# Four-layer trunk with attention, gated convolution and gated linear recurrence

A Trainium2 kernel in Tile, and a series of changes to it. Each change is traced through the code, then its result is given.

The kernel runs four layers, `KINDS = ["A", "B", "C", "A"]`, over 256 prompt tokens and 64 sample tokens held as 16 feature tiles. Each weight step is split into a high and a low float32r part and multiplied into `mm` PSUM tiles, and generator jobs on the lanes of `L` evacuate these tiles and carry attention, convolution or recurrence forward. `Pool` counts the slots of each tag, and a job yields until the slots it needs are free. In layer C, `gla` works one head at a time: scores in `sm` PSUM tiles are masked or copied into `at` and `ats`, and `norm` normalises and transposes the result into `on`. Tile places the semaphores between dependent instructions, `tc.keep_in_program_order` fixes the order of the matmuls issued through `T`, and a last pass turns the summed squares into the final scale.

## The inputs

The reference program's inputs, by name, type and shape:

~~~text
x_prompt: float32 [1, 256, 2048]
x_sample: float32 [8, 8, 2048]
cache_k: float32 [2, 8, 128, 4, 64]
cache_v: float32 [2, 8, 128, 4, 64]
state_conv: float32 [1, 8, 2, 2048]
state_hgrn: float32 [1, 8, 16, 128, 128]
ln_g: float32 [4, 2048]
final_g: float32 [2048]
a_w_in: float32 [2, 2048, 4608]
a_w_out: float32 [2, 2048, 2048]
a_sinks: float32 [2, 32]
b_w_in: float32 [1, 2048, 8192]
b_conv_w: float32 [1, 3, 2048]
b_w_out: float32 [1, 2048, 2048]
c_w_in: float32 [1, 2048, 8192]
c_norm_g: float32 [1, 128]
c_w_out: float32 [1, 2048, 2048]
c_lb_logits: float32 [4, 2048]
~~~

## The kernel

This version passes the check below. Parts that the changes do not touch are left out, as marked.

~~~python
from collections import deque
from contextlib import ExitStack
import numpy as np
import concourse.bass as bass
from concourse import mybir
F = mybir.dt.float32
R = mybir.dt.float32r
I32 = mybir.dt.int32
ACTF = mybir.ActivationFunctionType
ALU = mybir.AluOpType
AX = mybir.AxisListType
D = 2048
NM = 16
TP = 256
NB = 8
TS = 8
NTOK = TP + NB * TS
KINDS = ["A", "B", "C", "A"]
EPS = 1e-6
BIG = 1.0e30
PV_LN, PV_FIN, PV_CONV, PV_LB, PV_NG = 0, 64, 80, 128, 192
PV_SINK, PV_SSINK, PV_W = 193, 257, 261
LA_MASK, LA_SMASK, LA_C, LA_S, LA_PM, LA_W, LA_KV, LA_BD = 0, 384, 648, 968, 1288, 1292, 1292, 1548
LC_CM, LC_CMS, LC_SC, LC_BM, LC_BU, LC_ATS, LC_W, LC_AT, LC_ATZ, LC_END = 0, 128, 192, 512, 516, 524, 652, 652, 1164, 1420
LW = 1932
class Pool:
    def __init__(self, pool, tag, cap, words):
        self.pool, self.tag, self.cap, self.words, self.used, self.n = pool, tag, cap, words, 0, 0
    def ok(self, n=1):
        return self.used + n <= self.cap
    def get(self, shape, dtype=F):
        assert self.ok(), self.tag
        size = 1
        for s in shape[1:]:
            size *= s
        assert size <= self.words, (self.tag, shape)
        self.used += 1
        self.n += 1
        flat = self.pool.tile([128, self.words], dtype, tag=self.tag, name=f"{self.tag}_{self.n}")
        ap = flat[0:shape[0], 0:size]
        if len(shape) > 2:
            names = "abcde"[: len(shape) - 1]
            ap = ap.rearrange(
                f"p ({' '.join(names)}) -> p {' '.join(names)}", **{n: s for n, s in zip(names, shape[1:])}
            )
        return ap
    def free(self, n=1):
        self.used -= n
        assert self.used >= 0
# ... lines 50 to 55 left out
    def add(self, lane, gen):
        self.q[lane].append(gen)
    def pump(self):
        self.now += 1
        assert self.now < 100000, "the lanes wait for each other"
        for n in self.q:
            while self.at[n] <= self.now:
                if self.cur[n] is None:
                    if not self.q[n]:
                        break
                    self.cur[n] = self.q[n].popleft()
                try:
                    d = next(self.cur[n])
                    self.at[n] = self.now + d
                except StopIteration:
                    self.cur[n] = None
    def idle(self):
        return all(c is None for c in self.cur.values()) and not any(self.q.values())
RESERVE = 8
NORM_A = ((0, 0),)
Y = {"spt": 9, "spv": 7, "qk": 5, "pt": 9, "pv": 6, "nrm": 16}
def trunk_kernel(ctx, tc, ins, outs):
    nc = tc.nc
    M, V, A, G, SP = nc.tensor, nc.vector, nc.scalar, nc.gpsimd, nc.sync
    class T:
        @staticmethod
        def matmul(**kw):
            return tc.keep_in_program_order(M.matmul(**kw))
        @staticmethod
        def transpose(**kw):
            return tc.keep_in_program_order(M.transpose(**kw))
    def pool(name, bufs, **kw):
        return ctx.enter_context(tc.tile_pool(name=name, bufs=bufs, **kw))
# ... lines 89 to 102 left out
    L = Lanes(["evac", "att0", "att1", "smp", "gpr", "s0l", "gla", "nrm", "zy"])
    ident = const.tile([128, 128], F, name="ident")
    ones = const.tile([128, 128], F, name="ones")
    pv = const.tile([128, PV_W], F, name="pv")
    lbA = const.tile([128, NM], F, name="lbA")
    lbB = const.tile([128, NM], F, name="lbB")
    nghalf = const.tile([128, 1], F, name="nghalf")
    rb = const.tile([128, NTOK], F, name="rb")
    nsink = const.tile([128, PV_W - PV_SINK], F, name="nsink")
    acc = const.tile([128, NTOK], F, name="acc")
    qzs = const.tile([128, 2, 128], F, name="qzs")
    scv = const.tile([128, NM, 2 * NB], F, name="scv")
    xs_dram = [dram.tile([128, NM, NTOK], F, name=f"xs{i}") for i in range(2)]
# ... lines 116 to 127 left out
    def w_dma(to):
        while wstate["dma"] < min(to, npieces):
# ... lines 130 to 133 left out
            wstate["dma"] += 1
    def w_split(to, pin=lambda i: i):
        while wstate["split"] < min(to, npieces):
            i = wstate["split"]
# ... lines 138 to 146 left out
    def run_step(getx, evac):
# ... lines 148 to 178 left out
        L.add("evac", evac(ps))
    def pin(ins):
        return tc.keep_in_program_order(ins)
    pinned = {}
    def run_first():
        ps = [[mm.get([128, NTOK]) for _ in range(2)] for _ in range(2)]
        rt, wt = {}, {}
        def load(s, kq, a, b):
            if (s, kq) not in rt:
                rt[s, kq] = raw.get([128, 4, 256])
            pin(SP.dma_start(out=rt[s, kq][:, a:b],
                             in_=wsrc[s][kq].rearrange("p (k c) -> p k c", k=4)[:, a:b]))
        def load_x(p, o):
            pin(SP.dma_start(out=xt[p][:, o], in_=ins["xT"][:, 2 * p + o.start:2 * p + o.stop, :]))
        def split(s, kq, a, b):
            if s == 0:
                if (0, kq) not in wt:
                    wt[0, kq] = whp.get([128, 4, 256], R), wlp.get([128, 4, 256], R)
                h, l = (t[:, a:b] for t in wt[0, kq])
            else:
                if (1, kq, a // 2) not in wt:
                    wt[1, kq, a // 2] = dyn.get([128, 2, 256], R), dyn.get([128, 2, 256], R)
                h, l = (t[:, a % 2:a % 2 + b - a] for t in wt[1, kq, a // 2])
            src = rt[s, kq][:, a:b]
            pinned["act"] = pin(A.activation(out=h, in_=src, func=ACTF.Copy))
            pin(V.tensor_tensor(out=l, in0=src, in1=h.bitcast(F), op=ALU.subtract))
            if b == 4:
                raw.free()
        def tile_h(m):
            x = xt[m // 2][:, m % 2, :]
            g = pv[:, PV_LN + m:PV_LN + m + 1]
            h, l = hp.get([128, NTOK], R), hp.get([128, NTOK], R)
            pin(A.activation(out=h, in_=x, func=ACTF.Copy, scale=g))
            pin(V.scalar_tensor_tensor(out=l, in0=x, scalar=g, in1=h.bitcast(F), op0=ALU.mult, op1=ALU.subtract))
            hH[m], hL[m] = h, l
        def squares(p):
            if p == 0:
                sq.append(dyn.get([128, 2, NTOK]))
                t = sq[0]
            else:
                t = dyn.get([128, 2, NTOK])
            pinned["act"] = pin(A.activation(out=t, in_=xt[p], func=ACTF.Square))
            if p:
                pin(V.tensor_tensor(out=sq[0], in0=sq[0], in1=t, op=ALU.add))
                dyn.free()
            del xt[p]
            xo.free()
        def products(k, steps=(0, 1)):
            for s in steps:
                for o in range(2):
                    c = slice(o * 128, (o + 1) * 128)
                    if s == 0:
                        a, b = (t[:, k % 4, c] for t in wt[0, k // 4])
                    else:
                        a, b = (t[:, k % 2, c] for t in wt[1, k // 4, k % 4 // 2])
                    T.matmul(out=ps[s][o], lhsT=a, rhs=hH[k], start=(k == 0), stop=False)
                    T.matmul(out=ps[s][o], lhsT=a, rhs=hL[k], start=False, stop=False)
                    T.matmul(out=ps[s][o], lhsT=b, rhs=hH[k], start=False, stop=(k == 15))
                if s == 0 and k % 4 == 3:
                    whp.free()
                    wlp.free()
                if s == 1 and k % 2:
                    dyn.free(2)
        sq = []
        load_x(0, slice(0, 1))
        load(0, 0, 0, 2)
        load_x(0, slice(1, 2))
        load(1, 0, 0, 2)
        load_x(1, slice(0, 2))
        load(0, 0, 2, 4)
        load(1, 0, 2, 4)
        load_x(2, slice(0, 2))
        load(0, 1, 0, 4)
        load_x(3, slice(0, 2))
        load(1, 1, 0, 4)
        for p in (4, 5, 6, 7):
            load_x(p, slice(0, 2))
        pin(SP.dma_start(out=pv[:, 64:PV_W], in_=ins["pv"][:, 64:PV_W]))
        pin(SP.dma_start(out=ident, in_=ins["ident"]))
        for k in range(2):
            tile_h(k)
            split(0, 0, k, k + 1)
            split(1, 0, k, k + 1)
        for k in range(16):
            if k % 2 == 0 and k < 14:
                j = k + 2
                split(0, j // 4, j % 4, j % 4 + 2)
                tile_h(j)
                split(1, j // 4, j % 4, j % 4 + 2)
                tile_h(j + 1)
                if j % 4 == 2 and j < 8:
                    load(0, j // 4 + 2, 0, 4)
                    load(1, j // 4 + 2, 0, 4)
                squares(k // 2)
            if k < 14:
# ... lines 274 to 279 left out
        w_dma(9)
        w_split(9, pin)
        outs01 = []
        def out(s):
            for o in range(2):
                t = wk.get([128, NTOK])
                pin(A.activation(out=t, in_=ps[s][o], func=ACTF.Copy))
                mm.free()
                outs01.append(t)
# ... lines 289 to 292 left out
        out(1)
        pin(V.tensor_tensor(out=acc, in0=sq[0][:, 0, :], in1=sq[0][:, 1, :], op=ALU.add))
        dyn.free()
        return outs01[0:2], outs01[2:4]
    def wait(p, n=1):
        while not p.ok(n):
            yield 1
    def rsqrt(x, out, t, scratch_engine=None):
        V.tensor_scalar(out=out.bitcast(I32), in0=x.bitcast(I32), scalar1=1, scalar2=None,
                        op0=ALU.arith_shift_right)
        V.tensor_scalar(out=out.bitcast(I32), in0=out.bitcast(I32), scalar1=-1, scalar2=0x5F3759DF,
                        op0=ALU.mult, op1=ALU.add)
        V.tensor_scalar(out=x, in0=x, scalar1=-0.5, scalar2=None, op0=ALU.mult)
        for _ in range(3):
            V.tensor_tensor(out=t, in0=out, in1=out, op=ALU.mult)
            V.tensor_tensor(out=t, in0=t, in1=x, op=ALU.mult)
            V.scalar_tensor_tensor(out=out, in0=t, scalar=1.5, in1=out, op0=ALU.add, op1=ALU.mult)
# ... lines 310 to 312 left out
    def get_h(k):
        return (hH[k], hL[k]) if k in hH else None
    def get_y(k):
        return (yH[k // 2][:, k % 2, :], yL[k // 2][:, k % 2, :]) if (k in ydone) else None
# ... lines 317 to 336 left out
    def r_job(ticks=3):
        yield ticks
        yield from wait(sm)
        yield from wait(wk, 2)
        ps = sm.get([128, NTOK])
        T.matmul(out=ps, lhsT=ones, rhs=acc, start=True, stop=True)
        ms, t = wk.get([128, NTOK]), wk.get([128, NTOK])
        V.tensor_scalar(out=ms, in0=ps, scalar1=1.0 / D, scalar2=EPS, op0=ALU.mult, op1=ALU.add)
        sm.free()
        rsqrt(ms, rb, t)
        wk.free(2)
    def split_y(p, o, y):
        A.activation(out=yH[p][:, o, :], in_=y, func=ACTF.Copy)
        V.tensor_tensor(out=yL[p][:, o, :], in0=y, in1=yH[p][:, o, :].bitcast(F), op=ALU.subtract)
        ydone.add(2 * p + o)
    def evacuate(ps, words=NTOK):
        w = [wk.get([128, words]) for _ in range(2)]
        for o in range(2):
            V.tensor_tensor(out=w[o][:, 0:NTOK], in0=ps[o], in1=rb, op=ALU.mult)
            mm.free()
        return w
    def gate(w):
        t = wk.get([128, NTOK])
        A.activation(out=t, in_=w, func=ACTF.Tanh, scale=0.5)
        V.scalar_tensor_tensor(out=w, in0=t, scalar=1.0, in1=w, op0=ALU.add, op1=ALU.mult)
        wk.free()
# ... lines 363 to 365 left out
        def job(ps):
            while p not in xt:
                yield 1
            for o in range(2):
                if not last:
                    yield from wait(hp, 2)
                yield from wait(wk)
                V.tensor_tensor(out=xt[p][:, o, :], in0=xt[p][:, o, :], in1=ps[o], op=ALU.add)
                mm.free()
                if not last:
                    make_h(p, li + 1, o)
                if not last or p < 7:
                    add_sq(p, o)
                else:
                    t = wk.get([128, NTOK])
                    sq_last.append(t)
                    A.activation(out=t, in_=xt[p][:, o, :], func=ACTF.Square)
                if last:
                    m = 2 * p + o
                    A.activation(out=xt[p][:, o, :], in_=xt[p][:, o, :], func=ACTF.Copy,
                                 scale=pv[:, PV_FIN + m:PV_FIN + m + 1])
            if p == 7:
                for k in range(8):
                    del yH[k], yL[k]
                ydone.clear()
                dyn.free(16)
            if spill:
                L.add("smp", x_spill(p, 0 if KINDS[li + 1] == "C" else 1))
# ... lines 394 to 399 left out
    def x_back(p, src):
        yield 3
        yield from wait(xo)
        xt[p] = xo.get([128, 2, NTOK])
        SP.dma_start(out=xt[p], in_=src[:, 2 * p:2 * p + 2, :])
    def layer_a(li):
# ... lines 406 to 424 left out
        def prep():
            if j == 0:
                V.tensor_scalar(out=nsink, in0=pv[:, PV_SINK:PV_W], scalar1=-1.0, scalar2=None, op0=ALU.mult)
            V.tensor_tensor(out=rc, in0=rc, in1=rb, op=ALU.mult)
            V.tensor_tensor(out=rs, in0=rs, in1=rb, op=ALU.mult)
            yield 0
# ... lines 431 to 480 left out
        def q_evac(pr, gp):
            def job(ps):
                yield from wait(dyn, 11)
                qd = [dyn.get([128, 2, TP], R) for _ in range(2)]
                ql = dyn.get([128, 2, TP], R)
                for o in range(2):
                    yield from wait(wk, 2)
                    a = rope(ps[o])
                    for kv in range(2):
                        own, other = slice(64 * kv, 64 * kv + 64), slice(64 - 64 * kv, 128 - 64 * kv)
                        A.activation(out=qd[kv][own, o, :], in_=a[own, 0:TP], func=ACTF.Copy)
                        G.tensor_copy(out=qd[kv][other, o, :], in_=a[own, 0:TP])
                        V.tensor_tensor(out=ql[own, o, :], in0=a[own, 0:TP], in1=qd[kv][own, o, :].bitcast(F),
                                        op=ALU.subtract)
                    G.tensor_copy(out=qs[:, pr, 2 * gp + o, :], in_=a[:, TP:NTOK])
                    wk.free()
                L.add(f"att{gp % 2}", att_unit(pr, gp, qd, ql))
                if gp == 3:
                    L.add("smp", smp_job(pr))
            return job
        def att_unit(pr, gp, qd, ql):
# ... lines 502 to 504 left out
            P = {}
            blocks = (slice(0, 128), slice(128, 384))
            for o in range(2):
# ... lines 508 to 512 left out
                S = [[Sa[:, kv, :], Sb[:, kv, :]] for kv in range(2)]
# ... lines 514 to 548 left out
            for kv in range(2):
                yield from wait(dyn, 3)
                ph, pl, p1 = (dyn.get([128, 2, 2, 128], R) for _ in range(3))
                parts[kv] = (ph, pl, p1)
# ... lines 553 to 567 left out
            yield Y["pv"]
            yield from wait(xo)
            u = 4 * pr + gp
            o_sb = xo.get([128, 2, TP])
            yield from wait(dyn)
            t = dyn.get([128, 2, 2, 128])
            for kv in range(2):
# ... lines 575 to 592 left out
        def smp_job(pr):
            while not (kdone[0] and vdone[0]):
                yield 1
            for hb in range(2):
# ... lines 597 to 617 left out
                for b2 in range(2):
                    yield from wait(sm)
                    yield from wait(wk)
                    yield from wait(tiny, 3)
                    b0 = 4 * hb + 2 * b2
                    S = sm.get([128, 272])
# ... lines 624 to 688 left out
        def z_evac(pr, gp):
            def job(ps):
                yield from wait(wk, 2)
                ws = evacuate(ps)
                for o in range(2):
                    yield from wait(wk)
                    gate(ws[o])
                while zout[0] >= 3:
                    yield 1
                zout[0] += 1
                L.add("zy", z_mult(4 * pr + gp, pr, gp, ws))
            return job
        def z_mult(u, pr, gp, ws):
            while u not in ot or not sdone[pr]:
                yield 1
            while not dyn.ok(2 if adone[0] == 8 else 9):
                yield 1
            yH[u], yL[u] = dyn.get([128, 2, NTOK], R), dyn.get([128, 2, NTOK], R)
            for o in range(2):
                w = ws[o]
                V.scalar_tensor_tensor(out=w[:, 0:TP], in0=w[:, 0:TP], scalar=0.5, in1=ot[u][:, o, :],
                                       op0=ALU.mult, op1=ALU.mult)
                V.scalar_tensor_tensor(out=w[:, TP:NTOK], in0=w[:, TP:NTOK], scalar=0.5,
                                       in1=qs[:, pr, 2 * gp + o, :], op0=ALU.mult, op1=ALU.mult)
                split_y(u, o, w)
                wk.free()
            del ot[u]
            xo.free()
            zout[0] -= 1
            if u == 7:
                kHLdone()
            L.add("smp", x_back(u, ins["xT"] if li == 0 else xs_dram[1]))
# ... lines 721 to 744 left out
    def layer_b(li):
        UW = 2 + TP + NB * (TS + 2)
        rb2 = []
        def prep():
            yield from wait(wk)
            rb2.append(wk.get([128, NTOK]))
            V.tensor_tensor(out=rb2[0], in0=rb, in1=rb, op=ALU.mult)
# ... lines 752 to 755 left out
        def b_pair(p):
# ... lines 757 to 763 left out
            def x_evac(ps):
                for o in range(2):
# ... lines 766 to 771 left out
                    V.tensor_tensor(out=u[:, 2:TP + 2], in0=ps[o][:, 0:TP], in1=c[:, 0:TP], op=ALU.mult)
                    V.tensor_tensor(out=samples(u)[:, :, 2:TS + 2], in0=by_b(ps[o]), in1=by_b(c), op=ALU.mult)
                    mm.free()
                    wk.free()
# ... lines 776 to 782 left out
                    G.tensor_copy(out=ucp[:, m, 2:18].rearrange("p (b t) -> p b t", b=NB),
                                  in_=samples(u)[:, :, TS:TS + 2])
                    wk.free()
            def b_evac(ps):
                for o in range(2):
# ... lines 788 to 791 left out
                    G.tensor_tensor(out=b[:, 0:TP], in0=b[:, 0:TP], in1=cv[:, 0:TP], op=ALU.mult)
                    G.tensor_tensor(out=by_b(b), in0=by_b(b), in1=samples(cv)[:, :, 0:TS], op=ALU.mult)
                    wk.free()
                    st[o] = b
            def z_evac(ps):
                yield from wait(wk, 2)
                ws = evacuate(ps)
                yield from wait(dyn, 2)
                yH[p], yL[p] = dyn.get([128, 2, NTOK], R), dyn.get([128, 2, NTOK], R)
                for o in range(2):
                    w = ws[o]
                    yield from wait(wk)
                    gate(w)
                    V.scalar_tensor_tensor(out=w, in0=w, scalar=0.5, in1=st[o], op0=ALU.mult, op1=ALU.mult)
                    split_y(p, o, w)
                    wk.free(2)
                if p == 7:
                    yield 4
                    SP.dma_start(out=outs["conv"], in_=ucp)
                    wk.free(2)
            return c_evac, x_evac, b_evac, z_evac
        ucp = wk.get([128, NM, 18])
        L.add("evac", prep())
        for p in range(8):
            for e in b_pair(p):
                run_step(get_h, e)
        free_h()
        for p in range(8):
            run_step(get_y, out_evac(p, li))
    def layer_c(li):
        lc = lcp.get([128, LW])
        SP.dma_start(out=lc[:, 0:LC_W], in_=ins["const_c"])
        G.memset(lc[:, LC_AT:LC_END], 0.0)
        atts = [lc[:, LC_AT + 256 * i:LC_AT + 256 * i + 256].rearrange("p (u t) -> p u t", u=2) for i in range(2)]
        attss = [lc[:, LC_ATZ + 128 * i:LC_ATZ + 128 * i + 128] for i in range(2)]
        G.memset(qzs, 0.0)
        cmask = lc[:, LC_CM:LC_CM + 128].bitcast(I32)
        cmask_s = lc[0:64, LC_CMS:LC_CMS + 64].bitcast(I32)
        keep = lc[:, LC_SC:LC_SC + NTOK]
        bmask = lc[:, LC_BM:LC_BM + 4]
        umask = lc[:, LC_BU:LC_BU + NB]
        s0 = {}
        qs0 = {}
        on = {}
        done = set()
        def prep():
            yield from wait(wk, 2)
            e, t = wk.get([128, 4, NM]), wk.get([128, NM])
            lg = pv[:, PV_LB:PV_LB + 64].rearrange("p (l m) -> p l m", l=4)
            V.tensor_tensor(out=t, in0=lg[:, 0, :], in1=lg[:, 1, :], op=ALU.max)
            V.tensor_tensor(out=t, in0=t, in1=lg[:, 2, :], op=ALU.max)
            V.tensor_tensor(out=t, in0=t, in1=lg[:, 3, :], op=ALU.max)
            for i in range(4):
                V.tensor_tensor(out=e[:, i, :], in0=lg[:, i, :], in1=t, op=ALU.subtract)
            A.activation(out=e, in_=e, func=ACTF.Exp)
            V.tensor_tensor(out=t, in0=e[:, 0, :], in1=e[:, 1, :], op=ALU.add)
            V.tensor_tensor(out=t, in0=t, in1=e[:, 2, :], op=ALU.add)
            V.tensor_tensor(out=t, in0=t, in1=e[:, 3, :], op=ALU.add)
            V.reciprocal(out=t, in_=t)
            V.tensor_tensor(out=lbA, in0=e[:, 1, :], in1=e[:, 2, :], op=ALU.add)
            V.tensor_tensor(out=lbA, in0=lbA, in1=t, op=ALU.mult)
            V.tensor_scalar(out=lbB, in0=lbA, scalar1=-0.5, scalar2=0.5, op0=ALU.mult, op1=ALU.add)
            V.tensor_scalar(out=lbA, in0=lbA, scalar1=0.5, scalar2=0.5, op0=ALU.mult, op1=ALU.add)
            V.tensor_scalar(out=nghalf, in0=pv[:, PV_NG:PV_NG + 1], scalar1=0.5, scalar2=None, op0=ALU.mult)
            wk.free(2)
        def chunks(t, c):
            return t[:, 0:TP].rearrange("p (u c t) -> p u c t", u=2, c=4)[:, :, c, :]
        def c_pair(p):
            st = {}
            def load_s0(h):
                yield from wait(bg)
                s0[h] = bg.get([128, NB, 128])
                SP.dma_start(out=s0[h], in_=ins["s0"][h].rearrange("k b v -> k (b v)").rearrange(
                    "k (b v) -> k b v", b=NB))
            def q_evac(ps):
                L.add("smp", load_s0(2 * p))
                L.add("smp", load_s0(2 * p + 1))
                yield from wait(wk, 3)
                ws = evacuate(ps)
                for o in range(2):
                    yield from wait(wk)
                    gate(ws[o])
                    st["q", o] = ws[o]
            def f_evac(ps):
                yield from wait(wk, 5)
                ws = evacuate(ps, NTOK + NB * TS)
                for o in range(2):
                    h = 2 * p + o
                    yield from wait(wk, 3)
                    q, kz, f = st["q", o], ws[o], ws[o][:, 0:NTOK]
                    G.memset(kz[:, NTOK:], 0.0)
                    f1, d, P = wk.get([128, NTOK]), wk.get([128, NTOK]), wk.get([128, NTOK])
                    A.activation(out=f, in_=f, func=ACTF.Tanh, scale=0.5)
                    V.tensor_scalar(out=f, in0=f, scalar1=lbB[:, h:h + 1], scalar2=lbA[:, h:h + 1], op0=ALU.mult,
                                    op1=ALU.add)
                    G.tensor_tensor(out=f1, in0=f, in1=keep, op=ALU.mult)
                    G.tensor_tensor(out=d, in0=f, in1=f1, op=ALU.subtract)
                    V.tensor_tensor_scan(out=P, data0=f1, data1=d, initial=0.0, op0=ALU.mult, op1=ALU.add)
                    wk.free(2)
                    ki = f
                    V.tensor_scalar(out=ki, in0=f, scalar1=-1.0, scalar2=1.0, op0=ALU.mult, op1=ALU.add)
                    rP = wk.get([128, NTOK])
                    V.reciprocal(out=rP, in_=P)
                    V.tensor_tensor(out=ki, in0=ki, in1=rP, op=ALU.mult)
                    wk.free()
                    V.scalar_tensor_tensor(out=q, in0=q, scalar=0.5, in1=P, op0=ALU.mult, op1=ALU.mult)
                    st["k", o] = (kz, P)
            def i_evac(ps):
                yield from wait(wk, 2)
                ws = evacuate(ps, NTOK + NB * TS)
                for o in range(2):
                    L.add("gpr", gla_prep(2 * p + o, st["q", o], *st["k", o], ws[o]))
            return q_evac, f_evac, i_evac
        def gla_prep(h, q, ki, P, v):
            while not (tiny.ok()):
                yield 1
# ... lines 908 to 929 left out
            G.tensor_tensor(out=ks, in0=ki[:, 0:TP].rearrange("p (c t) -> p c t", c=8),
                            in1=bc(fac[:, 0:8], 8), op=ALU.mult)
            G.tensor_tensor(out=kE, in0=ks, in1=bc(fac[:, 26:34], 8), op=ALU.mult)
            G.tensor_tensor(out=qE, in0=q[:, 128:TP].rearrange("p (c t) -> p c t", c=4),
                            in1=bc(fe[:, 0:4], 4), op=ALU.mult)
            for u in range(2):
                qv = q[:, u * 128:(u + 1) * 128].rearrange("p (c t) -> p c t", c=4)
                G.tensor_tensor(out=mq[:, u, 0:3, :], in0=qv[:, 1:4, :], in1=bc(fq[:, u, 0:3], 3),
                                op=ALU.mult)
                G.tensor_tensor(out=mq[:, u, 3:5, :], in0=qv[:, 2:4, :], in1=bc(fq[:, u, 3:5], 2),
                                op=ALU.mult)
                G.tensor_copy(out=mq[:, u, 5, :], in_=qv[:, 3, :])
            L.add("s0l", inter(h, q))
            L.add("gla", gla(h, q, (ki, ks, kE, mq, qE, fac), v))
        def gla(h, q, kk, v):
            yield 4
            ki, ks, kE, mq, qE, fac = kk
            at, ats = atts[h % 2], attss[h % 2]
            V.tensor_tensor(out=v[:, NTOK:].rearrange("p (b t) -> p b t", b=NB),
                            in0=ki[:, TP:NTOK].rearrange("p (b t) -> p b t", b=NB),
                            in1=fac[:, 8:16].unsqueeze(2).to_broadcast([128, NB, TS]), op=ALU.mult)
            yield 4
            while not (sm.ok(2) and xo.ok(4) and wk.ok(1)):
                yield 1
            vk = xo.get([128, 2, 2, 128])
            pt = sm.get([128, 2, 2, 128])
            for u in range(2):
                T.transpose(out=pt[:, 0, u, :], in_=v[:, u * 128:(u + 1) * 128], identity=ident)
                T.transpose(out=pt[:, 1, u, :],
                            in_=kE[:, 4 * u:4 * u + 4, :].rearrange("p c t -> p (c t)"), identity=ident)
            A.activation(out=vk, in_=pt, func=ACTF.Copy)
            p2 = sm.get([128, 128])
            T.transpose(out=p2, in_=v[:, TP:], identity=ident)
            kv, vs = xo.get([128, 2, 2, 128], R), wk.get([128, 128])
            lo, hi = slice(0, 64), slice(64, 128)
            both = [64, 2, 128]
            pk, pv_ = (p2[x].unsqueeze(1).to_broadcast(both) for x in (hi, lo))
            A.activation(out=kv[hi, :, 0, :], in_=pk, func=ACTF.Copy)
            A.activation(out=kv[lo, :, 1, :], in_=pv_, func=ACTF.Copy)
            V.tensor_tensor(out=kv[lo, :, 0, :], in0=pk, in1=kv[hi, :, 0, :].bitcast(F), op=ALU.subtract)
            A.activation(out=kv[hi, :, 1, :], in_=pv_, func=ACTF.Copy)
            A.activation(out=vs, in_=p2, func=ACTF.Copy)
            for u in range(2):
                own, last = slice(32 * u, 32 * u + 32), slice(96 - 32 * u, 128 - 32 * u)
                A.activation(out=kv[last, u, 0, :], in_=p2[64 + 32 * u:96 + 32 * u], func=ACTF.Copy)
                V.tensor_tensor(out=kv[last, u, 1, :], in0=p2[own], in1=kv[own, u, 1, :].bitcast(F),
                                op=ALU.subtract)
            sm.free(2)
            wk.free(2)
            vb = []
            for u in range(2):
                t = xo.get([128, 4, 128], R)
                G.tensor_tensor(out=t, in0=kv[:, u, 1, :].bitcast(F).unsqueeze(1).to_broadcast([128, 4, 128]),
                                in1=umask[:, 4 * u:4 * u + 4].unsqueeze(2).to_broadcast([128, 4, 128]),
                                op=ALU.mult)
                vb.append(t)
            yield 2
            yield from wait(sm, 2)
            a, a2 = sm.get([128, 2, 128]), sm.get([128, 2, 192])
            for u in range(2):
                c = slice(u * 128, (u + 1) * 128)
                T.matmul(out=a[:, u, :], lhsT=ki[:, c], rhs=q[:, c], start=True, stop=True)
                T.matmul(out=a2[:, u, :], lhsT=ks[:, 4 * u:4 * u + 4, :].rearrange("p c t -> p (c t)"),
                         rhs=mq[:, u, :, :].rearrange("p c t -> p (c t)"), start=True, stop=True)
            V.copy_predicated(out=at, mask=cmask.unsqueeze(1).to_broadcast([128, 2, 128]), data=a)
            A.activation(out=at[0:32, :, 32:128], in_=a2[0:32, :, 0:96], func=ACTF.Copy)
            A.activation(out=at[32:64, :, 64:128], in_=a2[32:64, :, 96:160], func=ACTF.Copy)
            A.activation(out=at[64:96, :, 96:128], in_=a2[64:96, :, 160:192], func=ACTF.Copy)
            sm.free(2)
            wk.free(2)
            yield from wait(sm)
            b = sm.get([128, 320])
            T.matmul(out=b[:, 256:320], lhsT=ki[:, TP:NTOK + NB * TS], rhs=q[:, TP:NTOK], start=True, stop=True)
            for u in range(2):
                T.matmul(out=b[:, u * 128:(u + 1) * 128], lhsT=vk[:, 1, u, :], rhs=vk[:, 0, u, :], start=True,
                         stop=True)
            wk.free()
            yield from wait(wk)
            s1 = wk.get([128, 2, 128])
            V.copy_predicated(out=ats[0:64].rearrange("p (g t) -> p g t", g=4)[:, :, 0:16],
                              mask=cmask_s.rearrange("p (g t) -> p g t", g=4),
                              data=b[0:64, 256:320].rearrange("p (g t) -> p g t", g=4))
            A.activation(out=s1[:, 0, :], in_=b[:, 0:128], func=ACTF.Copy)
            V.scalar_tensor_tensor(out=s1[:, 1, :], in0=s1[:, 0, :], scalar=fac[:, 38:39], in1=b[:, 128:256],
                                   op0=ALU.mult, op1=ALU.add)
            sm.free()
            yield 4
            SP.dma_start(out=outs["hgrn_p"][h], in_=s1[:, 1, :])
            while h not in qs0:
                yield 1
            r = qs0.pop(h)
            yield from wait(sm)
            ob = sm.get([128, 3, 128])
            T.matmul(out=ob[:, 0, :], lhsT=at[:, 0, :], rhs=vk[:, 0, 0, :], start=True, stop=True)
            T.matmul(out=ob[:, 1, :], lhsT=at[:, 1, :], rhs=vk[:, 0, 1, :], start=True, stop=False)
            T.matmul(out=ob[:, 1, :], lhsT=qE.rearrange("p c t -> p (c t)"), rhs=s1[:, 0, :], start=False, stop=True)
            T.matmul(out=ob[:, 2, :], lhsT=ats, rhs=vs, start=True, stop=True)
            wk.free(4)
            xo.free()
            while not (wk.ok(2) and tiny.ok(3)):
                yield 1
            o, sq, ss = wk.get([128, 3, 128]), wk.get([128, 128]), tiny.get([128, 3])
            V.tensor_tensor(out=o[:, 2, :], in0=ob[:, 2, :], in1=r, op=ALU.add)
            A.activation(out=o[:, 0:2, :], in_=ob[:, 0:2, :], func=ACTF.Copy)
            for i in range(3):
                A.activation(out=sq, in_=ob[:, i, :] if i < 2 else o[:, 2, :], func=ACTF.Square,
                             accum_out=ss[:, i:i + 1])
            sm.free()
            wk.free(2)
            L.add("nrm", norm(h, o, ss))
            for u in range(2):
                yield from wait(sm)
                sp = sm.get([128, 4, 128])
                T.matmul(out=sp, lhsT=kv[:, u, 0, :], rhs=vb[u], start=True, stop=True)
                for i in range(4):
                    bb = 4 * u + i
# ... lines 1046 to 1048 left out
                yield 1
            xo.free(3)
            tiny.free()
            yield 4
            SP.dma_start(out=outs["hgrn_s"][h], in_=s0[h])
            bg.free()
        def inter(h, q):
            while h not in s0:
                yield 1
            yield from wait(wk)
# ... lines 1059 to 1063 left out
            for g in range(4):
                c = slice(32 * g, 32 * g + 32)
                T.matmul(out=ps[c], lhsT=qz[:, c], rhs=s0[h][:, 2 * g:2 * g + 2, :], start=True, stop=True)
            V.tensor_scalar(out=r, in0=ps[:, 0, :], scalar1=bmask[:, 0:1], scalar2=None, op0=ALU.mult)
            V.scalar_tensor_tensor(out=r, in0=ps[:, 1, :], scalar=bmask[:, 1:2], in1=r, op0=ALU.mult, op1=ALU.add)
            sm.free()
            yield 3
            qs0[h] = r
        def norm(h, o, ss):
            r, t = tiny.get([128, 3]), tiny.get([128, 3])
            V.tensor_scalar(out=ss, in0=ss, scalar1=1.0 / 128, scalar2=EPS, op0=ALU.mult, op1=ALU.add)
            rsqrt(ss, r, t)
            for i in range(3):
                V.tensor_scalar(out=o[:, i, :], in0=o[:, i, :], scalar1=r[:, i:i + 1], scalar2=None, op0=ALU.mult)
            tiny.free(3)
            yield Y["nrm"]
            yield from wait(sm)
            if h % 2 == 0:
                yield from wait(xo)
                on[h // 2] = xo.get([128, 2, NTOK])
            pt = sm.get([128, 384])
            for i in range(3):
                T.transpose(out=pt[:, i * 128:(i + 1) * 128], in_=o[:, i, :], identity=ident)
            A.activation(out=on[h // 2][:, h % 2, 0:TP], in_=pt[:, 0:TP], func=ACTF.Copy)
            A.activation(out=on[h // 2][:, h % 2, TP:NTOK].rearrange("p (g t) -> p g t", g=4),
                         in_=pt[:, TP:].rearrange("p (g t) -> p g t", g=4)[:, :, 0:16], func=ACTF.Copy)
            sm.free()
            wk.free()
            done.add(h)
        def z_evac(p):
            def job(ps):
                yield from wait(wk, 2)
                ws = evacuate(ps)
                for o in range(2):
                    yield from wait(wk)
                    gate(ws[o])
                L.add("zy", z_mult(p, ws))
            return job
        def z_mult(p, ws):
            while not (2 * p in done and 2 * p + 1 in done):
                yield 1
            yield from wait(dyn, 2)
            yH[p], yL[p] = dyn.get([128, 2, NTOK], R), dyn.get([128, 2, NTOK], R)
            for o in range(2):
                w = ws[o]
                V.scalar_tensor_tensor(out=w, in0=w, scalar=nghalf, in1=on[p][:, o, :], op0=ALU.mult,
                                       op1=ALU.mult)
                split_y(p, o, w)
                wk.free()
            del on[p]
            xo.free()
            if p == 7:
                lcp.free()
        L.add("evac", prep())
        for p in range(8):
            for e in c_pair(p):
                run_step(get_h, e)
            if p >= 2:
                run_step(get_h, z_evac(p - 2))
        for p in (6, 7):
            run_step(get_h, z_evac(p))
        free_h()
        for p in range(8):
            L.add("smp", x_back(p, xs_dram[0]))
        for p in range(8):
            run_step(get_y, out_evac(p, li))
    for p in range(8):
        xt[p] = xo.get([128, 2, NTOK])
    V.memset(ones, 1.0)
    A.dma_start(out=pv[:, 0:64], in_=ins["pv"][:, 0:64])
    warm = tiny.get([128, 8])
    A.activation(out=warm, in_=ones[:, 0:8], func=ACTF.Square)
    tiny.free()
    wps = sm.get([128, 128])
    for i in range(8):
        M.matmul(out=wps, lhsT=ones, rhs=ones, start=(i == 0), stop=(i == 7))
    sm.free()
    first = run_first()
    L.add("evac", r_job(6))
    sq_last = []
    for li, kind in enumerate(KINDS):
        {"A": layer_a, "B": layer_b, "C": layer_c}[kind](li)
        if li + 1 < len(KINDS):
            L.add("evac", r_job())
    while not L.idle():
        L.pump()
    r, t, x = tiny.get([128, 3]), tiny.get([128, 3]), tiny.get([128, 3])
    V.memset(x, 1.0)
    V.tensor_tensor(out=acc, in0=acc, in1=sq_last[0], op=ALU.add)
    sizes = [(0, 128), (128, 128), (256, 64)]
    ps = [sm.get([128, 1]) for _ in sizes]
    for a in (acc, sq_last[1]):
        for i, (c, n) in enumerate(sizes):
            T.matmul(out=ps[i][0:n], lhsT=a[:, c:c + n], rhs=ones[:, 0:1], start=(a is acc), stop=(a is not acc))
    for i, (c, n) in enumerate(sizes):
        V.tensor_scalar(out=x[0:n, i:i + 1], in0=ps[i][0:n], scalar1=1.0 / D, scalar2=EPS, op0=ALU.mult, op1=ALU.add)
    rsqrt(x, r, t)
    pr = sm.get([128, NTOK])
    for i, (c, n) in enumerate(sizes):
        T.matmul(out=pr[:, c:c + n], lhsT=r[0:n, i:i + 1].to_broadcast([n, 128]), rhs=ident[0:n, 0:n], start=True,
                 stop=True)
    for p in range(8):
        for o in (0, 1) if p == 0 else (slice(0, 2),):
            o = slice(o, o + 1) if p == 0 else o
            V.tensor_tensor(out=xt[p][:, o], in0=xt[p][:, o],
                            in1=pr.unsqueeze(1).to_broadcast([128, o.stop - o.start, NTOK]), op=ALU.mult)
            (SP if p % 2 else A).dma_start(out=outs["yT"][:, 2 * p + o.start:2 * p + o.stop, :], in_=xt[p][:, o])
def _steps(w, cols, rows=None):
    if rows is not None:
        w = w[rows]
    w = w[:, cols].reshape(4, 4, 128, -1, 256)
    return np.ascontiguousarray(w.transpose(3, 0, 2, 1, 4)).reshape(-1, 4, 128, 1024)
def _heads():
    i = np.arange(2048).reshape(2, 2, 8, 64)
    return i.transpose(0, 2, 1, 3).reshape(2048)
def _consts():
    inv = np.power(np.float32(500000.0), -np.arange(8, dtype=np.float32) * np.float32(2.0) / np.float32(16))
    pos = np.concatenate([np.arange(TP), np.tile(2048 + np.arange(TS), NB)]).astype(np.float32)
# ... lines 1182 to 1187 left out
    a[:, 0:384] = np.where(np.concatenate([ok0, okp, ok0], 1), 0.0, BIG)
    t = (np.arange(128) % TS)[:, None]
    new = np.arange(TS)[None, :] <= t
    a[:, LA_SMASK:LA_SMASK + 264] = np.where(np.concatenate([k > t, new, k > t], 1), 0.0, BIG)
    a[:, LA_PM:LA_PM + 4] = np.arange(128)[:, None] // TS == np.arange(4)[None, :]
    a[:, LA_C:LA_C + NTOK] = 1.0
    for h in (0, 64):
# ... lines 1195 to 1200 left out
    m[:, 0:128] = (i // 32 == o // 32) & (i <= o)
    m[0:64, 128:192] = ((i // TS == o // TS) & (i <= o))[0:64, 0:64]
    for n in range(2):
        m[64:128, LC_ATS + 64 * n:LC_ATS + 64 * n + 64] = np.eye(64)
    m[:, LC_BM:LC_BM + 4] = (i % 32) // TS == np.arange(4)[None, :]
    blk = i // 32
    for u in range(2):
        m[:, LC_BU + 4 * u:LC_BU + 4 * u + 4] = ((i % 32) // TS == np.arange(4)[None, :]) & (blk != 1 - u)
    m[:, 192:512] = np.concatenate([np.arange(TP) % 32 != 0, np.arange(NB * TS) % TS != 0])[None, :]
    return a, m, np.eye(128, dtype=np.float32)
def _layout(x_prompt, x_sample, cache_k, cache_v, state_conv, state_hgrn, ln_g, final_g, a_w_in, a_w_out, a_sinks,
            b_w_in, b_conv_w, b_w_out, c_w_in, c_norm_g, c_w_out, c_lb_logits):
    def feat(x):
        return x.reshape(-1, NM, 128).transpose(2, 0, 1).reshape(128, -1)
    x = np.concatenate([x_prompt.reshape(TP, D), x_sample.reshape(NB * TS, D)])
    hd = _heads()
    acols = np.concatenate([np.arange(2048, 2560), hd, 2560 + hd])
# ... lines 1218 to 1247 left out
_OUTS = {
# ... lines 1249 to 1265 left out
def kernel(**inputs):
# ... lines 1267 to 1271 left out
    for name, a in _layout(**{n: np.asarray(v) for n, v in inputs.items()}).items():
        a = np.ascontiguousarray(a)
        arrays[f"in_{name}_dram"] = a
        ins[name] = nc.dram_tensor(f"in_{name}_dram", a.shape, mybir.dt.from_np(a.dtype), kind="ExternalInput").ap()
    for name, shape in _OUTS.items():
        outs[name] = nc.dram_tensor(f"out_{name}_dram", shape, F, kind="ExternalOutput").ap()
# ... lines 1278 to 1282 left out
~~~

## The check

Each version is built for the chip and then run in the instruction-level simulator with its race detector on. The run must end, and the outputs must be finite and agree with the reference within bounds. A version can fail by a data race (a PSUM bank conflict among them), a semaphore race, a deadlock, NaN or inf, wrong values, a read of memory that it has not written, or a refusal by the build. The simulator fills memory that was never written with NaN and refuses most reads of bytes that still belong to an earlier tile. Tile gives a tile its slot at its first write; tiles of one tag take their slots in the order in which the code first writes them, while other ready work may be reordered; a deadlock over slots is found when the kernel is built.

## Change 1, to the kernel above

~~~diff
--- before.py
+++ after.py
@@ -825,6 +825,8 @@
         atts = [lc[:, LC_AT + 256 * i:LC_AT + 256 * i + 256].rearrange("p (u t) -> p u t", u=2) for i in range(2)]
         attss = [lc[:, LC_ATZ + 128 * i:LC_ATZ + 128 * i + 128] for i in range(2)]
         G.memset(qzs, 0.0)
+        for c in range(3):
+            G.memset(lc[32 * c:32 * c + 32, LC_CM + 32 * c + 32:LC_CM + 128], 1.0)
         cmask = lc[:, LC_CM:LC_CM + 128].bitcast(I32)
         cmask_s = lc[0:64, LC_CMS:LC_CMS + 64].bitcast(I32)
         keep = lc[:, LC_SC:LC_SC + NTOK]
@@ -984,31 +986,35 @@
                                 op=ALU.mult)
                 vb.append(t)
             yield 2
-            yield from wait(sm, 2)
-            a, a2 = sm.get([128, 2, 128]), sm.get([128, 2, 192])
+            yield from wait(sm)
+            ab = sm.get([128, 320])
+            a = ab[:, 0:TP].rearrange("p (u t) -> p u t", u=2)
             for u in range(2):
-                c = slice(u * 128, (u + 1) * 128)
-                T.matmul(out=a[:, u, :], lhsT=ki[:, c], rhs=q[:, c], start=True, stop=True)
-                T.matmul(out=a2[:, u, :], lhsT=ks[:, 4 * u:4 * u + 4, :].rearrange("p c t -> p (c t)"),
-                         rhs=mq[:, u, :, :].rearrange("p c t -> p (c t)"), start=True, stop=True)
+                for c in range(4):
+                    x, t0 = slice(32 * c, 32 * c + 32), u * 128 + 32 * c
+                    T.matmul(out=a[x, u, x], lhsT=ki[:, t0:t0 + 32], rhs=q[:, t0:t0 + 32], start=True, stop=True)
+            for u in range(2):
+                for c in range(3):
+                    first_q = (0, 3, 5)[c]
+                    T.matmul(out=a[32 * c:32 * c + 32, u, 32 * c + 32:128], lhsT=ks[:, 4 * u + c, :],
+                             rhs=mq[:, u, first_q:first_q + 3 - c, :].rearrange("p c t -> p (c t)"), start=True, stop=True)
+            for u in range(2):
+                x, t0 = slice(32 * u, 32 * u + 32), TP + 32 * u
+                T.matmul(out=ab[x, t0:t0 + 32], lhsT=ki[:, t0:t0 + 32], rhs=q[:, t0:t0 + 32], start=True, stop=True)
             V.copy_predicated(out=at, mask=cmask.unsqueeze(1).to_broadcast([128, 2, 128]), data=a)
-            A.activation(out=at[0:32, :, 32:128], in_=a2[0:32, :, 0:96], func=ACTF.Copy)
-            A.activation(out=at[32:64, :, 64:128], in_=a2[32:64, :, 96:160], func=ACTF.Copy)
-            A.activation(out=at[64:96, :, 96:128], in_=a2[64:96, :, 160:192], func=ACTF.Copy)
-            sm.free(2)
+            V.copy_predicated(out=ats[0:64].rearrange("p (g t) -> p g t", g=4)[:, :, 0:16],
+                              mask=cmask_s.rearrange("p (g t) -> p g t", g=4),
+                              data=ab[0:64, 256:320].rearrange("p (g t) -> p g t", g=4))
+            sm.free()
             wk.free(2)
             yield from wait(sm)
-            b = sm.get([128, 320])
-            T.matmul(out=b[:, 256:320], lhsT=ki[:, TP:NTOK + NB * TS], rhs=q[:, TP:NTOK], start=True, stop=True)
+            b = sm.get([128, 256])
             for u in range(2):
                 T.matmul(out=b[:, u * 128:(u + 1) * 128], lhsT=vk[:, 1, u, :], rhs=vk[:, 0, u, :], start=True,
                          stop=True)
             wk.free()
             yield from wait(wk)
             s1 = wk.get([128, 2, 128])
-            V.copy_predicated(out=ats[0:64].rearrange("p (g t) -> p g t", g=4)[:, :, 0:16],
-                              mask=cmask_s.rearrange("p (g t) -> p g t", g=4),
-                              data=b[0:64, 256:320].rearrange("p (g t) -> p g t", g=4))
             A.activation(out=s1[:, 0, :], in_=b[:, 0:128], func=ACTF.Copy)
             V.scalar_tensor_tensor(out=s1[:, 1, :], in0=s1[:, 0, :], scalar=fac[:, 38:39], in1=b[:, 128:256],
                                    op0=ALU.mult, op1=ALU.add)
@@ -1148,19 +1154,21 @@
     while not L.idle():
         L.pump()
     r, t, x = tiny.get([128, 3]), tiny.get([128, 3]), tiny.get([128, 3])
-    V.memset(x, 1.0)
     V.tensor_tensor(out=acc, in0=acc, in1=sq_last[0], op=ALU.add)
-    sizes = [(0, 128), (128, 128), (256, 64)]
-    ps = [sm.get([128, 1]) for _ in sizes]
+    ps = sm.get([128, 3])
     for a in (acc, sq_last[1]):
-        for i, (c, n) in enumerate(sizes):
-            T.matmul(out=ps[i][0:n], lhsT=a[:, c:c + n], rhs=ones[:, 0:1], start=(a is acc), stop=(a is not acc))
-    for i, (c, n) in enumerate(sizes):
-        V.tensor_scalar(out=x[0:n, i:i + 1], in0=ps[i][0:n], scalar1=1.0 / D, scalar2=EPS, op0=ALU.mult, op1=ALU.add)
+        for i, c in enumerate((0, 128, 192)):
+            T.matmul(out=ps[:, i:i + 1], lhsT=a[:, c:c + 128], rhs=ones[:, 0:1], start=(a is acc and i == 0),
+                     stop=(a is not acc and i == 2), skip_group_check=True)
+    wps = sm.get([128, 128])
+    for i in range(9):
+        T.matmul(out=wps, lhsT=ones, rhs=ones, start=(i == 0), stop=(i == 8))
+    sm.free()
+    V.tensor_scalar(out=x, in0=ps, scalar1=1.0 / D, scalar2=EPS, op0=ALU.mult, op1=ALU.add)
     rsqrt(x, r, t)
     pr = sm.get([128, NTOK])
-    for i, (c, n) in enumerate(sizes):
-        T.matmul(out=pr[:, c:c + n], lhsT=r[0:n, i:i + 1].to_broadcast([n, 128]), rhs=ident[0:n, 0:n], start=True,
+    for i, (c, n) in enumerate([(0, 128), (128, 128), (256, 64)]):
+        T.matmul(out=pr[:, c:c + n], lhsT=r[:, i:i + 1].to_broadcast([128, 128]), rhs=ident[:, 128 - n:128], start=True,
                  stop=True)
     for p in range(8):
         for o in (0, 1) if p == 0 else (slice(0, 2),):
~~~

The change builds `gla`'s scores blockwise in one tile `ab`, sets blocks of `cmask` to 1.0, and computes the final statistics in one three-column `ps`. Two things are to be checked: whether both `copy_predicated` calls take values only from blocks of `ab` that matmuls wrote, with unwritten blocks harmless to read, and whether one `start` gives all three columns of `ps` correct sums.

For each `u`, `a` has 16 blocks of 32 x 32. The matmuls write 4 on the diagonal and 3 + 2 + 1 above it; the 6 below, such as `a[32:64, u, 0:32]`, have no writer in this tile. The mask is zero there, so only written blocks reach `at`. The mask limits what is stored, however: `data=a` is an operand of all 128 x 2 x 128 elements. In the `sm` slot that `ab` reuses, the lower blocks still belong to the earlier tile, and the simulator refuses the read.

The copy into `ats` has the same fault: two of the four blocks of `ab[0:64, 256:320]` are unwritten. The copy into `at` is met first. A chip would read stale words and drop them by the mask.

In `ps`, the one `start` covers 128 partitions. The Trainium skill's page "PSUM — Partial Sum Buffer" says that it clears the bits of the whole bank, so columns 1 and 2 overwrite on the first pass and add on the second. The sums there are correct.

Verdict: it reads memory that it has not written, or goes out of bounds.

Result: the version read memory that it had not written, or went out of bounds.

~~~text
RuntimeError: Attempt to read data for psum tensor sm_127_11453 (id: 267) accessed memory that's potentially conflicting with
  - sm_123_11339 (line 39, 
~~~

## Change 2, to the kernel above

~~~diff
--- before.py
+++ after.py
@@ -1084,9 +1084,7 @@
             pt = sm.get([128, 384])
             for i in range(3):
                 T.transpose(out=pt[:, i * 128:(i + 1) * 128], in_=o[:, i, :], identity=ident)
-            A.activation(out=on[h // 2][:, h % 2, 0:TP], in_=pt[:, 0:TP], func=ACTF.Copy)
-            A.activation(out=on[h // 2][:, h % 2, TP:NTOK].rearrange("p (g t) -> p g t", g=4),
-                         in_=pt[:, TP:].rearrange("p (g t) -> p g t", g=4)[:, :, 0:16], func=ACTF.Copy)
+            A.activation(out=on[h // 2][:, h % 2, :], in_=pt[:, 0:NTOK], func=ACTF.Copy)
             sm.free()
             wk.free()
             done.add(h)
@@ -1094,26 +1092,23 @@
             def job(ps):
                 yield from wait(wk, 2)
                 ws = evacuate(ps)
+                while not (2 * p in done and 2 * p + 1 in done):
+                    yield 1
+                yield from wait(dyn, 2)
+                yH[p], yL[p] = dyn.get([128, 2, NTOK], R), dyn.get([128, 2, NTOK], R)
                 for o in range(2):
+                    w = ws[o]
                     yield from wait(wk)
-                    gate(ws[o])
-                L.add("zy", z_mult(p, ws))
+                    gate(w)
+                    V.scalar_tensor_tensor(out=w, in0=w, scalar=nghalf, in1=on[p][:, o, :], op0=ALU.mult,
+                                           op1=ALU.mult)
+                    split_y(p, o, w)
+                    wk.free()
+                del on[p]
+                xo.free()
+                if p == 7:
+                    lcp.free()
             return job
-        def z_mult(p, ws):
-            while not (2 * p in done and 2 * p + 1 in done):
-                yield 1
-            yield from wait(dyn, 2)
-            yH[p], yL[p] = dyn.get([128, 2, NTOK], R), dyn.get([128, 2, NTOK], R)
-            for o in range(2):
-                w = ws[o]
-                V.scalar_tensor_tensor(out=w, in0=w, scalar=nghalf, in1=on[p][:, o, :], op0=ALU.mult,
-                                       op1=ALU.mult)
-                split_y(p, o, w)
-                wk.free()
-            del on[p]
-            xo.free()
-            if p == 7:
-                lcp.free()
         L.add("evac", prep())
         for p in range(8):
             for e in c_pair(p):
@@ -1131,13 +1126,6 @@
         xt[p] = xo.get([128, 2, NTOK])
     V.memset(ones, 1.0)
     A.dma_start(out=pv[:, 0:64], in_=ins["pv"][:, 0:64])
-    warm = tiny.get([128, 8])
-    A.activation(out=warm, in_=ones[:, 0:8], func=ACTF.Square)
-    tiny.free()
-    wps = sm.get([128, 128])
-    for i in range(8):
-        M.matmul(out=wps, lhsT=ones, rhs=ones, start=(i == 0), stop=(i == 7))
-    sm.free()
     first = run_first()
     L.add("evac", r_job(6))
     sq_last = []
~~~

The change makes `norm` copy `pt[:, 0:NTOK]` in one activation, moves `z_mult`'s work into `z_evac`'s job, and drops the warm-up instructions. Two things are to be checked: whether columns `TP:NTOK` of `pt` hold the sample tokens in the order `on` needs, and whether the "evac" lane can wait for `done` while the other lanes still get every buffer they need.

In `inter`, rows `32 * g` to `32 * g + 31` multiply `s0[h][:, 2 * g:2 * g + 2, :]`, and `bmask`, built from `(i % 32) // TS`, keeps one batch in the first 8 rows and the other in the next 8. The copy into `ats` also fills only `[:, :, 0:16]` of four groups of 32. After the transpose, columns 256 to 383 of `pt` therefore hold 16 tokens and 16 padding columns, four times over.

`pt[:, 0:NTOK]` stops at column 319, after two groups. Sample columns 0 to 15 of `on` are right, 16 to 31 and 48 to 63 receive padding, and 32 to 47 receive tokens 16 to 31. Tokens 32 to 63 never arrive. Prompt columns `0:TP` are unaffected.

The heads that `z_evac` waits for were queued by `i_evac` earlier on the same lane, and `pump` steps the other lanes meanwhile. The waiting job holds two `wk` tiles, as `z_mult` did, and its `mm` slots are already free. That wait ends, and 48 of 64 sample tokens are gated with wrong values of `on`.

Verdict: it gives wrong values.

Result: the version gave wrong values.

~~~text
output 0 (1, 256, 2048): relative error 2.088e-06 (under 2e-2 is asked for); farthest at (0, 109, 1600): 13.127492904663086 for 13.127524375915527
output 1 (8, 8, 2048): relative error 1.074e+00 (under 2e-2 is asked for); farthest at (6, 4, 1355): 7.226379871368408 for -9.151164054870605
output 2 (2, 1, 128, 4, 64): relative error 1.674e-06 (under 2e-2 is asked for); farthest at (1, 0, 118, 1, 16): 0.7463746666908264 for 0.7463646531105042
output 3 (2, 1, 128, 4, 64): relative error 1.659e-06 (under 2e-2 is asked for); farthest at (1, 0, 57, 2, 38): -0.03197415918111801 for -0.03198426961898804
output 4 (2, 8, 128, 4, 64): relative error 1.893e-01 (under 2e-2 is asked for); farthest at (1, 4, 123, 3, 39): -1.6934680938720703 for 2.9230289459228516
[cut]
~~~

## Change 3, to the kernel above

~~~diff
--- before.py
+++ after.py
@@ -984,31 +984,35 @@
                                 op=ALU.mult)
                 vb.append(t)
             yield 2
-            yield from wait(sm, 2)
-            a, a2 = sm.get([128, 2, 128]), sm.get([128, 2, 192])
+            yield from wait(sm)
+            ab = sm.get([128, 320])
+            a = ab[:, 0:TP].rearrange("p (u t) -> p u t", u=2)
             for u in range(2):
-                c = slice(u * 128, (u + 1) * 128)
-                T.matmul(out=a[:, u, :], lhsT=ki[:, c], rhs=q[:, c], start=True, stop=True)
-                T.matmul(out=a2[:, u, :], lhsT=ks[:, 4 * u:4 * u + 4, :].rearrange("p c t -> p (c t)"),
-                         rhs=mq[:, u, :, :].rearrange("p c t -> p (c t)"), start=True, stop=True)
+                for c in range(4):
+                    x, t0 = slice(32 * c, 32 * c + 32), u * 128 + 32 * c
+                    T.matmul(out=a[x, u, x], lhsT=ki[:, t0:t0 + 32], rhs=q[:, t0:t0 + 32], start=True, stop=True)
+            for u in range(2):
+                for c in range(3):
+                    first_q = (0, 3, 5)[c]
+                    T.matmul(out=a[32 * c:32 * c + 32, u, 32 * c + 32:128], lhsT=ks[:, 4 * u + c, :],
+                             rhs=mq[:, u, first_q:first_q + 3 - c, :].rearrange("p c t -> p (c t)"), start=True, stop=True)
+            for u in range(2):
+                x, t0 = slice(32 * u, 32 * u + 32), TP + 32 * u
+                T.matmul(out=ab[x, t0:t0 + 32], lhsT=ki[:, t0:t0 + 32], rhs=q[:, t0:t0 + 32], start=True, stop=True)
             V.copy_predicated(out=at, mask=cmask.unsqueeze(1).to_broadcast([128, 2, 128]), data=a)
-            A.activation(out=at[0:32, :, 32:128], in_=a2[0:32, :, 0:96], func=ACTF.Copy)
-            A.activation(out=at[32:64, :, 64:128], in_=a2[32:64, :, 96:160], func=ACTF.Copy)
-            A.activation(out=at[64:96, :, 96:128], in_=a2[64:96, :, 160:192], func=ACTF.Copy)
-            sm.free(2)
+            V.copy_predicated(out=ats[0:64].rearrange("p (g t) -> p g t", g=4)[:, :, 0:16],
+                              mask=cmask_s.rearrange("p (g t) -> p g t", g=4),
+                              data=ab[0:64, 256:320].rearrange("p (g t) -> p g t", g=4))
+            sm.free()
             wk.free(2)
             yield from wait(sm)
-            b = sm.get([128, 320])
-            T.matmul(out=b[:, 256:320], lhsT=ki[:, TP:NTOK + NB * TS], rhs=q[:, TP:NTOK], start=True, stop=True)
+            b = sm.get([128, 256])
             for u in range(2):
                 T.matmul(out=b[:, u * 128:(u + 1) * 128], lhsT=vk[:, 1, u, :], rhs=vk[:, 0, u, :], start=True,
                          stop=True)
             wk.free()
             yield from wait(wk)
             s1 = wk.get([128, 2, 128])
-            V.copy_predicated(out=ats[0:64].rearrange("p (g t) -> p g t", g=4)[:, :, 0:16],
-                              mask=cmask_s.rearrange("p (g t) -> p g t", g=4),
-                              data=b[0:64, 256:320].rearrange("p (g t) -> p g t", g=4))
             A.activation(out=s1[:, 0, :], in_=b[:, 0:128], func=ACTF.Copy)
             V.scalar_tensor_tensor(out=s1[:, 1, :], in0=s1[:, 0, :], scalar=fac[:, 38:39], in1=b[:, 128:256],
                                    op0=ALU.mult, op1=ALU.add)
@@ -1148,19 +1152,21 @@
     while not L.idle():
         L.pump()
     r, t, x = tiny.get([128, 3]), tiny.get([128, 3]), tiny.get([128, 3])
-    V.memset(x, 1.0)
     V.tensor_tensor(out=acc, in0=acc, in1=sq_last[0], op=ALU.add)
-    sizes = [(0, 128), (128, 128), (256, 64)]
-    ps = [sm.get([128, 1]) for _ in sizes]
+    ps = sm.get([128, 3])
     for a in (acc, sq_last[1]):
-        for i, (c, n) in enumerate(sizes):
-            T.matmul(out=ps[i][0:n], lhsT=a[:, c:c + n], rhs=ones[:, 0:1], start=(a is acc), stop=(a is not acc))
-    for i, (c, n) in enumerate(sizes):
-        V.tensor_scalar(out=x[0:n, i:i + 1], in0=ps[i][0:n], scalar1=1.0 / D, scalar2=EPS, op0=ALU.mult, op1=ALU.add)
+        for i, c in enumerate((0, 128, 192)):
+            T.matmul(out=ps[:, i:i + 1], lhsT=a[:, c:c + 128], rhs=ones[:, 0:1], start=(a is acc and i == 0),
+                     stop=(a is not acc and i == 2), skip_group_check=True)
+    wps = sm.get([128, 128])
+    for i in range(9):
+        T.matmul(out=wps, lhsT=ones, rhs=ones, start=(i == 0), stop=(i == 8))
+    sm.free()
+    V.tensor_scalar(out=x, in0=ps, scalar1=1.0 / D, scalar2=EPS, op0=ALU.mult, op1=ALU.add)
     rsqrt(x, r, t)
     pr = sm.get([128, NTOK])
-    for i, (c, n) in enumerate(sizes):
-        T.matmul(out=pr[:, c:c + n], lhsT=r[0:n, i:i + 1].to_broadcast([n, 128]), rhs=ident[0:n, 0:n], start=True,
+    for i, (c, n) in enumerate([(0, 128), (128, 128), (256, 64)]):
+        T.matmul(out=pr[:, c:c + n], lhsT=r[:, i:i + 1].to_broadcast([128, 128]), rhs=ident[:, 128 - n:128], start=True,
                  stop=True)
     for p in range(8):
         for o in (0, 1) if p == 0 else (slice(0, 2),):
~~~

The change computes `gla`'s scores blockwise in one tile `ab`, replaces the three activations into `at` by the existing `copy_predicated`, and computes the final statistics in one `ps`. Two things are to be checked: whether `cmask` as loaded selects every block of `at` that the output needs, and whether the blocks of `ab` that no matmul writes can be read without effect.

`cmask` comes from `m[:, 0:128] = (i // 32 == o // 32) & (i <= o)`, which is nonzero only inside the four diagonal blocks of 32 x 32. `at` starts as zeros from `G.memset(lc[:, LC_AT:LC_END], 0.0)`. The three activations that filled the six blocks above the diagonal are gone, so the products of `ks` and `mq` stay in `ab`. That is a fault of values, which only the comparison of outputs after the run can meet.

The matmuls into `a` write, for each `u`, 4 diagonal blocks and 3 + 2 + 1 above them, 10 of 16. The 6 below, such as `a[32:64, u, 0:32]`, have no writer in this tile, yet `V.copy_predicated(out=at, ...)` takes `data=a` whole; its mask limits what is stored, not the range of the operand. In the reused `sm` slot those bytes still belong to the earlier tile, so the simulator refuses the read during the run, before any comparison. The copy into `ats`, with two unwritten blocks of four, comes after it. For these unwritten blocks a chip would read stale words and discard them by the zero mask.

Verdict: it reads memory that it has not written, or goes out of bounds.

Result: the version read memory that it had not written, or went out of bounds.

~~~text
RuntimeError: Attempt to read data for psum tensor sm_127_11450 (id: 267) accessed memory that's potentially conflicting with
  - sm_123_11336 (line 39, 
~~~

## Change 4, to the kernel above

~~~diff
--- before.py
+++ after.py
@@ -1006,9 +1006,6 @@
             wk.free()
             yield from wait(wk)
             s1 = wk.get([128, 2, 128])
-            V.copy_predicated(out=ats[0:64].rearrange("p (g t) -> p g t", g=4)[:, :, 0:16],
-                              mask=cmask_s.rearrange("p (g t) -> p g t", g=4),
-                              data=b[0:64, 256:320].rearrange("p (g t) -> p g t", g=4))
             A.activation(out=s1[:, 0, :], in_=b[:, 0:128], func=ACTF.Copy)
             V.scalar_tensor_tensor(out=s1[:, 1, :], in0=s1[:, 0, :], scalar=fac[:, 38:39], in1=b[:, 128:256],
                                    op0=ALU.mult, op1=ALU.add)
@@ -1148,19 +1145,21 @@
     while not L.idle():
         L.pump()
     r, t, x = tiny.get([128, 3]), tiny.get([128, 3]), tiny.get([128, 3])
-    V.memset(x, 1.0)
     V.tensor_tensor(out=acc, in0=acc, in1=sq_last[0], op=ALU.add)
-    sizes = [(0, 128), (128, 128), (256, 64)]
-    ps = [sm.get([128, 1]) for _ in sizes]
+    ps = sm.get([128, 3])
     for a in (acc, sq_last[1]):
-        for i, (c, n) in enumerate(sizes):
-            T.matmul(out=ps[i][0:n], lhsT=a[:, c:c + n], rhs=ones[:, 0:1], start=(a is acc), stop=(a is not acc))
-    for i, (c, n) in enumerate(sizes):
-        V.tensor_scalar(out=x[0:n, i:i + 1], in0=ps[i][0:n], scalar1=1.0 / D, scalar2=EPS, op0=ALU.mult, op1=ALU.add)
+        for i, c in enumerate((0, 128, 192)):
+            T.matmul(out=ps[:, i:i + 1], lhsT=a[:, c:c + 128], rhs=ones[:, 0:1], start=(a is acc and i == 0),
+                     stop=(a is not acc and i == 2), skip_group_check=True)
+    wps = sm.get([128, 128])
+    for i in range(9):
+        T.matmul(out=wps, lhsT=ones, rhs=ones, start=(i == 0), stop=(i == 8))
+    sm.free()
+    V.tensor_scalar(out=x, in0=ps, scalar1=1.0 / D, scalar2=EPS, op0=ALU.mult, op1=ALU.add)
     rsqrt(x, r, t)
     pr = sm.get([128, NTOK])
-    for i, (c, n) in enumerate(sizes):
-        T.matmul(out=pr[:, c:c + n], lhsT=r[0:n, i:i + 1].to_broadcast([n, 128]), rhs=ident[0:n, 0:n], start=True,
+    for i, (c, n) in enumerate([(0, 128), (128, 128), (256, 64)]):
+        T.matmul(out=pr[:, c:c + n], lhsT=r[:, i:i + 1].to_broadcast([128, 128]), rhs=ident[:, 128 - n:128], start=True,
                  stop=True)
     for p in range(8):
         for o in (0, 1) if p == 0 else (slice(0, 2),):
~~~

The change removes the `copy_predicated` into `ats` from `gla`, and computes the final statistics in one three-column `ps`, with nine matmuls into `wps` added. Two things are to be checked: whether `ats` holds the masked sample scores when the matmul into `ob[:, 2, :]` reads it, and whether a single `start` on the first column of `ps` gives all three columns correct sums.

`attss` lies in columns `LC_ATZ` 1164 to `LC_END` 1420 of `lc`, which `G.memset(lc[:, LC_AT:LC_END], 0.0)` sets to zero. The matmul into `b[:, 256:320]` still forms the sample scores, and the removed `copy_predicated` was the step that moved them, masked, into `ats[0:64]`. The scores now stop in PSUM, where only `b[:, 0:256]` is read further, for `s1`. `T.matmul(out=ob[:, 2, :], lhsT=ats, rhs=vs, start=True, stop=True)` then multiplies zeros, and `o[:, 2, :]` becomes `r` alone, the part carried by `s0`. Everything stays finite, but each sample token loses the contribution of the new tokens of its own batch, itself included.

In `ps`, the matmul with `start` covers all 128 partitions. The Trainium skill's page "PSUM — Partial Sum Buffer" states that such a matmul clears the bits of the whole bank in the quadrants it writes. Columns 1 and 2 therefore overwrite on the first pass, and all three add on the second. Column 2 holds tokens 192 to 319, and `ident[:, 64:128]` picks 256 to 319. The statistics hold; the sample tokens entering them are wrong.

Verdict: it gives wrong values.

Result: the version gave wrong values.

~~~text
output 0 (1, 256, 2048): relative error 2.088e-06 (under 2e-2 is asked for); farthest at (0, 109, 1600): 13.127492904663086 for 13.127524375915527
output 1 (8, 8, 2048): relative error 1.269e+00 (under 2e-2 is asked for); farthest at (2, 5, 464): 9.091987609863281 for -7.985442638397217
output 2 (2, 1, 128, 4, 64): relative error 1.674e-06 (under 2e-2 is asked for); farthest at (1, 0, 118, 1, 16): 0.7463746666908264 for 0.7463646531105042
output 3 (2, 1, 128, 4, 64): relative error 1.659e-06 (under 2e-2 is asked for); farthest at (1, 0, 57, 2, 38): -0.03197415918111801 for -0.03198426961898804
output 4 (2, 8, 128, 4, 64): relative error 2.240e-01 (under 2e-2 is asked for); farthest at (1, 5, 125, 0, 24): -3.1239912509918213 for 1.8984018564224243
[cut]
~~~
